# A change to a kernel

A Trainium2 kernel in raw Bass. Each change is traced through the code before it is run; then its result is given, and at the end why.

## The inputs

From the reference program:

~~~python
D_MODEL = 2048
BATCH = 1
SEQ = 256
DEPTH = 1
D_MIX = D_MODEL
CONV_WIDTH = D_MIX // 4
CONV_GROUPS = 4
CONV_GROUP_DIM = CONV_WIDTH // CONV_GROUPS
CONV_K = 3
ATTN_HEAD_DIM = 64
ATTN_HEADS = (D_MIX // 4) // ATTN_HEAD_DIM
ATTN_KV_HEADS = 2
ATTN_WIDTH = ATTN_HEADS * ATTN_HEAD_DIM
ATTN_KV_WIDTH = ATTN_KV_HEADS * ATTN_HEAD_DIM
WINDOW = 128
ATTN_BLOCK = 128
GDN_HEAD_DIM = 128
GDN_WIDTH = D_MIX - CONV_WIDTH - ATTN_WIDTH
GDN_HEADS = GDN_WIDTH // GDN_HEAD_DIM
GDN_CONV_K = 4
GDN_CHUNK = 64
D_FF = 4 * D_MODEL
EPS = 1e-6
IN_SPLITS = (CONV_WIDTH, CONV_WIDTH, CONV_WIDTH,
             ATTN_WIDTH, ATTN_KV_WIDTH, ATTN_KV_WIDTH,
             GDN_WIDTH, GDN_WIDTH, GDN_WIDTH, GDN_WIDTH,
             GDN_HEADS, GDN_HEADS)
D_IN = sum(IN_SPLITS)
kernel_name = "hybrid_parallel_heads_conv_swa_gdn"
_drawn_inputs = setup_inputs
def setup_inputs(seed: int = 0) -> dict:
    key = jax.random.key(seed)
    ks = jax.random.split(key, 18)
    f32 = jnp.float32
    def nrm(k, shape, scale):
        return jax.random.normal(k, shape, f32) * scale
    def gain(k, shape):
        return 1.0 + 0.05 * jax.random.normal(k, shape, f32)
    dt = jnp.exp(jax.random.uniform(ks[12], (DEPTH, GDN_HEADS), f32, math.log(1e-3), math.log(1e-1)))
    return {
        "x": nrm(ks[0], (BATCH, SEQ, D_MODEL), 1.0),
        "norm1_g": gain(ks[1], (DEPTH, D_MODEL)),
        "w_in": nrm(ks[2], (DEPTH, D_MODEL, D_IN), D_MODEL ** -0.5),
        "conv_w": nrm(ks[3], (DEPTH, CONV_K, CONV_WIDTH), CONV_K ** -0.5),
        "conv_out_g": gain(ks[4], (DEPTH, CONV_WIDTH)),
        "q_norm_g": gain(ks[5], (DEPTH, ATTN_HEAD_DIM)),
        "k_norm_g": gain(ks[6], (DEPTH, ATTN_HEAD_DIM)),
        "attn_sinks": nrm(ks[7], (DEPTH, ATTN_HEADS), 1.0),
        "attn_out_g": gain(ks[8], (DEPTH, ATTN_WIDTH)),
        "gdn_conv_w": nrm(ks[9], (DEPTH, GDN_CONV_K, 3 * GDN_WIDTH), GDN_CONV_K ** -0.5),
        "gdn_A_log": jnp.log(jax.random.uniform(ks[10], (DEPTH, GDN_HEADS), f32, 1.0, 16.0)),
        "gdn_dt_bias": dt + jnp.log(-jnp.expm1(-dt)),
        "gdn_norm_g": gain(ks[11], (DEPTH, GDN_HEAD_DIM)),
        "w_out": nrm(ks[13], (DEPTH, D_MIX, D_MODEL), D_MIX ** -0.5),
        "norm2_g": gain(ks[14], (DEPTH, D_MODEL)),
        "w_up": nrm(ks[15], (DEPTH, D_MODEL, D_FF), D_MODEL ** -0.5),
        "w_down": nrm(ks[16], (DEPTH, D_FF, D_MODEL), D_FF ** -0.5),
    }
def setup_inputs(seed=0):
    import zlib
    import numpy as np
    out = dict(_drawn_inputs(seed))
    spreads = {}
    factors = {'conv_out_g': 2.78, 'attn_sinks': 64.0, 'attn_out_g': 2.87, 'gdn_norm_g': 2.981}
    for name, (base, spread) in spreads.items():
        noise = np.random.default_rng([zlib.crc32(name.encode()), seed]).standard_normal(out[name].shape)
        drawn = base * np.exp(spread * noise) if base else spread * noise
        out[name] = __import__('jax').numpy.asarray(drawn.astype(out[name].dtype))
    for name, factor in factors.items():
        out[name] = (out[name] * factor).astype(out[name].dtype)
    return out
~~~

## The kernel

This version passes the check below. Parts that the changes do not touch are left out, as marked.

~~~python
from contextlib import ExitStack
from math import log
import concourse.bass as bass
from concourse import mybir
F32 = mybir.dt.float32
F32R = mybir.dt.float32r
ALU = mybir.AluOpType
ACT = mybir.ActivationFunctionType
AX_X = mybir.AxisListType.X
P = 128
EPS = 1e-6
NEG = -1e30
# ... lines 13 to 15 left out
def build(nc, x, norm1_g, w_in, conv_w, conv_out_g, q_norm_g, k_norm_g, attn_sinks, attn_out_g,
          gdn_conv_w, gdn_A_log, gdn_dt_bias, gdn_norm_g, w_out, norm2_g, w_up, w_down, out):
    S, D = x.shape[1], x.shape[2]
    FF = w_up.shape[2]
    MT = S // P
    KT = D // P
    NB = 512
    CT = NB // P
    KPC = 2
    CPB = KT // KPC
# ... lines 26 to 30 left out
    KV = 2
    HG, DG = gdn_A_log.shape[1], gdn_norm_g.shape[1]
# ... lines 33 to 41 left out
    BLOCKS = [("kv", AT_K), ("aq", AT_Q),
# ... lines 43 to 55 left out
    C_LOOP = C_MLP + CPB
    PER = CPB + NCB * CPG
# ... lines 58 to 61 left out
    assert PER % RING == 0 and C_LOOP % RING == 0
    A_KV = CPB + 1
    A_Q = 2 * CPB
# ... lines 65 to 74 stand in the diff
        def sb(name, shape, dt=F32):
            return ctx.enter_context(nc.sbuf_tensor(name, shape, dt))
        def sem(name):
# ... lines 78 to 81 left out
        x_sb = sb("x_sb", [P, MT, D])
# ... lines 83 to 87 left out
        tok = sb("tok", [P, MT, NB])
        fm_a = sb("fm_a", [P, CT, S])
        fm_b = sb("fm_b", [P, CT, S])
        buf = [sb(f"buf{i}", [P, 2 * NB]) for i in range(4)]
        buf += [x_sb[:, i // 2, (i % 2) * 2 * NB:(i % 2 + 1) * 2 * NB] for i in range(4)]
        half = [sb(f"half{i}", [P, NB]) for i in range(6)]
        ident = sb("ident", [P, P])
        ones = sb("ones", [P, P])
        ones_r = sb("ones_r", [P, P], F32R)
        pair_ones_r = sb("pair_ones_r", [P, P], F32R)
        upper = sb("upper", [P, P])
# ... lines 99 to 105 stand in the diff
        rows_b = half[0][0:56, P:2 * P]
        rows_n = half[0][0:KT, 2 * P:3 * P]
        cols_a = sb("cols_a", [P, 96])
        cols_b = sb("cols_b", [P, 56])
        heads_bc = sb("heads_bc", [P, 3, HG])
        ss = sb("ss", [P, MT, NCB])
        ssum = sb("ssum", [P, MT])
        rstd = sb("rstd", [P, MT])
        ba = sb("ba", [P, MT, BA])
        sc = [sb(f"sc{i}", [P, HG, MT]) for i in range(12)]
# ... lines 116 to 124 left out
        side = ctx.enter_context(nc.psum_tensor("side", [P, 4, NB], F32))
# ... lines 126 to 134 left out
        const_step = sem("const_step")
# ... lines 136 to 147 left out
        att_pT, att_pT1, att_pT0, att_o, att_oe, att_on = (sem(n) for n in (
            "att_pT", "att_pT1", "att_pT0", "att_o", "att_oe", "att_on"))
        cm_a, cm_prod, cm_first, cm_step, cm_out, cm_sq, cm_sum, cm_ln, cm_rs, cm_on = (sem(n) for n in (
            "cm_a", "cm_prod", "cm_first", "cm_step", "cm_out", "cm_sq", "cm_sum", "cm_ln", "cm_rs", "cm_on"))
        z_silu, z_prod = sem("z_silu"), sem("z_prod")
        ones_ready = sem("ones_ready")
        att_full, att_lo, cm_sqhi, cm_sqlo = (sem(n) for n in ("att_full", "att_lo", "cm_sqhi", "cm_sqlo"))
# ... lines 155 to 166 stand in the diff
            "hid_relu", "hid_turned", "hid_sq", "hid_hi", "hid_lo"))
        x_dram = x.rearrange("o (m p) d -> (o p) m d", p=P)
        out_dram = out.rearrange("o (m p) d -> (o p) m d", p=P)
# ... lines 170 to 177 left out
        def side_ps(i):
            return side[:, 2 * i:2 * i + 2].rearrange("p m n -> p (m n)")
        def tiles(t, n):
            return t.rearrange("p (a b) -> p a b", a=n)
        def over(t, n):
            return t.unsqueeze(1).to_broadcast([P, n, t.shape[1]])
# ... lines 184 to 186 left out
        vals = tiles(buf[1][:, NB:NB + MT * KV * DA], MT)
        p1 = tiles(buf[2][:], 4)
        p0 = tiles(half[0][:], 4)
        def turn_ps(which, j):
            if which == 0:
                return (side_ps(0), pair_ps(1), side_ps(1), side_ps(0))[j]
# ... lines 193 to 198 stand in the diff
        def block_ps(b):
            return side_ps(0) if b == NBLK - 1 else pair_ps(b % 2)
        def tap(b, k, t):
            first = {"gq": 0, "gk": HG, "gv": 2 * HG}[BLOCKS[b][0]]
            return k * GC_TILES + first + CT * ((b - 2) // 3) + t
        def raw_value(c):
            return 16 * (c // RING + 1) + 16 * min(c // RING + 1, CPB // RING)
        block = ctx.enter_context(nc.Block())
        @block.sync
        def _(sp):
# ... lines 209 to 253 left out
                             x_sb[:, :, n * NB:(n + 1) * NB]).then_inc(out_stored, 16)
            for m in range(MT):
# ... lines 256 to 262 stand in the diff
            def step(ins):
                steps[0] += 1
                ins.then_inc(const_step, 1)
                pool.wait_ge(const_step, steps[0])
            def where(t, base, pattern, mult, fill, op=ALU.is_ge):
                step(pool.affine_select(out=t, in_=t, compare_op=op, fill=fill, base=base,
                                        pattern=pattern, channel_multiplier=mult))
            step(pool.memset(ident[:], 1.0))
            where(ident[:], 0, [[-1, P]], 1, 0.0, ALU.is_equal)
            step(pool.memset(eps_col[:], EPS))
# ... lines 273 to 281 left out
            for i, v in enumerate((gdn_A_log, gdn_dt_bias, attn_sinks)):
                pool.dma_start(heads_bc[:, i], v[0].partition_broadcast(P)).then_inc(heads_loaded, 16)
            step(pool.memset(q_scale[:], -0.5 * log(DG)))
            step(pool.memset(ones[:], 1.0))
            step(pool.memset(upper[:], 1.0))
            where(upper[:], 0, [[1, P]], -1, 0.0)
            step(pool.memset(upper_add[:], 0.0))
            where(upper_add[:], 0, [[1, P]], -1, NEG)
            step(pool.memset(pair_ones[:], 0.0))
            step(pool.memset(pair_ones[0:DA, 0:DA], 1.0))
            step(pool.memset(pair_ones[DA:P, DA:P], 1.0))
# ... lines 293 to 307 stand in the diff
                if b == 0:
                    pool.wait_ge(att_on, 1)
                    pool.wait_ge(att_scores, KV)
                else:
                    pool.wait_ge(gdn_Y, 6 * b)
# ... lines 313 to 315 left out
            pool.wait_ge(att_oe, KV)
            square_of(buf[5], flat(fm_b[:]), att_full)
            squares_of_keys_and_queries(0)
            for b in range(2):
                h = slice(4 * b, 4 * b + 4)
                units = 2 * CT
                pool.wait_ge(gate_dve, 13)
                if b == 0:
                    pool.wait_ge(att_scores, KV)
                    pool.wait_ge(att_o, KV)
                else:
                    pool.wait_ge(gdn_Y, 6 * b)
# ... lines 328 to 348 stand in the diff
                else:
                    squares_of_keys_and_queries(1)
# ... lines 351 to 354 left out
        def _(act):
            def hi(loaded, slot, n=NB, used=None):
# ... lines 357 to 359 left out
                act.activation(w_hi[:, slot, :, 0:n], raw[:, slot, :, 0:n], ACT.Copy).then_inc(hi_ready, 1)
# ... lines 361 to 363 left out
            def inverse_root(ps, tmp, scale, waited, value, ln_sem, out_sem, bias=0.0):
                act.wait_ge(waited, value)
                act.activation(tmp, ps, ACT.Ln, scale=scale, bias=eps_col[:, 0:1]).then_inc(ln_sem, 1)
                act.wait_ge(ln_sem, value)
                act.activation(tmp, tmp, ACT.Exp, scale=-0.5, bias=bias).then_inc(out_sem, 1)
# ... lines 369 to 392 left out
            def mixed(order, first, src, gain, waited, value):
                act.wait_ge(waited, value)
                if gain is None:
                    act.activation(mix_hi[:, first:first + CT], src[:], ACT.Copy).then_inc(mix_hi_ready, 1)
# ... lines 397 to 401 left out
            def copy_block(b):
                act.wait_ge(chunk_done, after(b))
# ... lines 404 to 417 left out
            def side_work(c):
# ... lines 419 to 450 left out
                for kv in range(KV):
# ... lines 452 to 461 left out
                    if c == a + 6:
                        act.wait_ge(att_pT, kv + 1)
                        act.activation(buf[3][:], side_ps(0), ACT.Copy).then_inc(att_pT1, 1)
                    if c == a + 7:
                        act.wait_ge(att_o, kv + 1)
                        act.activation(fm_b[:, 2 * kv:2 * kv + 2].rearrange("p r (m q) -> p m r q", m=MT),
                                       side[:, 3].rearrange("p (m r q) -> p m r q", m=MT, r=2),
                                       ACT.Copy).then_inc(att_oe, 1)
                if c == A_NORM:
                    act.wait_ge(att_oe, KV)
# ... lines 472 to 499 left out
                if c == after(AT_CC) + 1:
                    act.wait_ge(blk_turned, AT_CC + 1)
                    act.activation(flat(fm_a[:]), pair_ps(AT_CC % 2), ACT.Copy).then_inc(cm_a, 1)
# ... lines 503 to 517 left out
                if c == after(AT_CB) + 5:
                    mixed(1, 0, fm_b, CO, cm_on, 1)
                for i in range(2):
                    b = AT_Z + i
                    if c == after(b) + 1:
                        act.wait_ge(blk_turned, b + 1)
# ... lines 524 to 536 stand in the diff
            def gdn(i, s):
                k_t, q_t, v_t = qkv[i]
                if s == 1:
                    if i:
                        act.wait_ge(gdn_on, i)
                    inverse_root(side_ps(0), buf[2][:], 1.0, gdn_sum, 2 * i + 1, gdn_ln, gdn_rs)
                if s == 2:
                    inverse_root(side_ps(1), buf[3][:], 1.0, gdn_sum, 2 * i + 2, gdn_ln, gdn_rs, bias=q_scale[:, 0:1])
                if s == 3:
                    act.wait_ge(gdn_grow, i + 1)
                    act.activation(tiles(half[0][:], CT),
                                   side_ps(0).rearrange("p (h m t) -> p h m t", h=CT, m=MT)[:, :, 1],
                                   ACT.Exp).then_inc(gdn_eg, 1)
# ... lines 550 to 582 stand in the diff
            hi_of(0)
            act.wait_ge(cols_ready, 1)
            for j in range(2):
                piece(0, j)
                hi_of(j + 1)
            act.wait_ge(const_step, 3)
            for c in range(C_LOOP):
                if c < CPB or c >= C_OUT:
# ... lines 591 to 605 left out
            def square_hidden(value):
                act.wait_ge(hid_turned, value)
                act.activation(flat(fm_a[:]), side_ps(1), ACT.Square).then_inc(hid_sq, 1)
            def hidden_hi(value):
                act.wait_ge(hid_sq, value)
                act.activation(mix_hi[:, 0:CT], fm_a[:], ACT.Copy).then_inc(hid_hi, 1)
            relu(C_LOOP)
            square_hidden(1)
            def turn(it, last=False):
                for s in range(PER):
# ... lines 616 to 624 left out
                    if last and s == CPB + 5:
                        act.wait_ge(hid_sq, FB)
                        act.activation(mix_hi[:, CT:2 * CT], fm_a[:], ACT.Copy).then_inc(hid_hi, 1)
# ... lines 628 to 633 left out
        def _(dve):
            def lo(ready, slot, n=NB):
                dve.wait_ge(hi_ready, ready)
                dve.tensor_tensor(w_lo[:, slot, :, 0:n], raw[:, slot, :, 0:n],
                                  w_hi[:, slot, :, 0:n].bitcast(F32), ALU.subtract).then_inc(lo_ready, 1)
# ... lines 639 to 641 left out
            def square(which, n):
# ... lines 643 to 650 left out
                dve.tensor_tensor_reduce(fm_a[:, 2:4].rearrange("p a b -> p (a b)"), cols, cols, 1.0, 0.0,
                                         ALU.mult, ALU.add, ss[:, 1, n:n + 1]).then_inc(ss_dve, 1)
            def sum_of_squares(which):
                dve.wait_ge(ss_act, NCB * (which + 1))
                dve.wait_ge(ss_dve, NCB * (which + 1))
                dve.tensor_reduce(ssum[:], ss[:], AX_X, ALU.add).then_inc(ssum_ready, 1)
            def piece(which, j):
                ps = turn_ps(which, j)
                for t in range(CT):
                    k = CT * j + t
                    if t % KPC == 0:
                        dve.wait_ge(h_hi_ready, which * CPB + k // KPC + 1)
# ... lines 663 to 667 left out
            def mixed(order, first, src, gain):
                dve.wait_ge(mix_hi_ready, order + 1)
                if gain is None:
                    dve.tensor_tensor(mix_lo[:, first:first + CT], src[:],
                                      mix_hi[:, first:first + CT].bitcast(F32), ALU.subtract).then_inc(mix_lo_ready, 1)
# ... lines 673 to 677 left out
            def add_group(done, pair, n):
                dve.wait_ge(chunk_done, done)
                cols = x_sb[:, :, n * NB:(n + 1) * NB]
                dve.tensor_tensor(cols, main[:, pair], cols, ALU.add).then_inc(group_added, 1)
# ... lines 682 to 689 left out
            def side_work(c):
# ... lines 691 to 705 left out
                if c == A_KV + 2:
                    dve.wait_ge(att_rs, 1)
                    dve.scalar_tensor_tensor(att_k, pair_ps(0)[:, 0:NB], cols_b[:, KG:KG + 1], buf[4][:, 0:NB],
                                             ALU.mult, ALU.mult).then_inc(att_qk, 1)
# ... lines 710 to 739 left out
                if c == A_Q + 2:
                    dve.wait_ge(att_rs, 2)
                    dve.scalar_tensor_tensor(buf[0][:], pair_ps(1), cols_b[:, QG:QG + 1], buf[4],
                                             ALU.mult, ALU.mult).then_inc(att_qk, 1)
                    dve.wait_ge(att_qk, 2)
                    dve.engine_nop().then_inc(pair_free, 1)
                for kv in range(KV):
# ... lines 747 to 757 left out
                    if c == a + 2:
# ... lines 759 to 765 left out
                        dve.tensor_scalar(nmx[:], mxs[:], -1.0, None, ALU.mult).then_inc(att_nm, 1)
# ... lines 767 to 772 left out
                    if c == a + 4:
                        dve.wait_ge(att_exp, kv + 1)
                        dve.tensor_tensor(dsum[:], den[:], es[:], ALU.add).then_inc(att_den, 1)
# ... lines 776 to 779 left out
                        dve.tensor_tensor(p0, p0, along(rden[:, 4:8], P), ALU.mult).then_inc(att_p, 1)
                    if c == a + 6:
                        dve.wait_ge(att_pT, kv + 1)
                        dve.tensor_copy(half[1][:], side[:, 2]).then_inc(att_pT0, 1)
                if c == A_NORM + 1:
# ... lines 785 to 787 left out
                    dve.tensor_tensor(rest, buf[5], rounded.bitcast(F32), ALU.subtract).then_inc(att_lo, 1)
                if c == A_NORM + 2:
                    dve.wait_ge(att_rs, 3)
                    dve.tensor_tensor(flat(fm_b[:]), flat(fm_b[:]), buf[4], ALU.mult).then_inc(att_on, 1)
# ... lines 792 to 811 left out
                if c == after(AT_CX) + 1:
                    dve.wait_ge(blk_turned, AT_CX + 1)
                    dve.wait_ge(cm_a, 1)
                    dve.tensor_tensor(flat(fm_a[:]), pair_ps(AT_CX % 2), flat(fm_a[:]), ALU.mult).then_inc(cm_prod, 1)
# ... lines 816 to 831 left out
                if c == after(AT_CB) + 1:
                    dve.wait_ge(blk_turned, AT_CB + 1)
                    dve.wait_ge(cm_step, 2)
                    dve.tensor_tensor(flat(fm_b[:]), pair_ps(AT_CB % 2), flat(fm_b[:]), ALU.mult).then_inc(cm_out, 1)
                if c == after(AT_CB) + 2:
# ... lines 837 to 839 left out
                    dve.tensor_tensor(rest, flat(fm_a[:]), rounded.bitcast(F32), ALU.subtract).then_inc(cm_sqlo, 1)
                if c == after(AT_CB) + 4:
                    dve.wait_ge(cm_rs, 1)
                    dve.engine_nop().then_inc(pair_free, 1)
                    dve.tensor_tensor(flat(fm_b[:]), flat(fm_b[:]), flat(tok[:]), ALU.mult).then_inc(cm_on, 1)
                if c == after(AT_CB) + 5:
                    mixed(1, 0, fm_b, CO)
                for i in range(2):
                    b = AT_Z + i
                    if b == NBLK - 1 and c == after(b):
                        dve.wait_ge(blk_copied, NBLK)
                        dve.engine_nop().then_inc(pair_free, 1)
                    if c == after(b) + 2:
                        dve.wait_ge(z_silu, i + 1)
                        if b < NBLK - 1:
                            dve.engine_nop().then_inc(pair_free, 1)
                        dve.wait_ge(gdn_on, i + 1)
# ... lines 857 to 862 stand in the diff
                h = slice(4 * i, 4 * i + 4)
                if s == 0:
                    for n in range(2):
# ... lines 866 to 868 left out
                        dve.tensor_tensor(rest, (buf[4], buf[0][:])[n], rounded.bitcast(F32), ALU.subtract).then_inc(gdn_sqlo, 1)
                if s == 2:
                    dve.wait_ge(gdn_rs, 2 * i + 1)
                    dve.tensor_tensor(flat(k_t[:]), flat(k_t[:]), buf[2][:], ALU.mult).then_inc(gdn_kn, 1)
                if s == 3:
                    dve.wait_ge(gdn_rs, 2 * i + 2)
                    dve.tensor_tensor(flat(q_t[:]), flat(q_t[:]), buf[3][:], ALU.mult).then_inc(gdn_qn, 1)
                    dve.wait_ge(gdn_eg, i + 1)
                    if i == 0:
                        dve.wait_ge(att_scores, KV)
                    else:
                        dve.wait_ge(gdn_Y, 6 * i)
                    dve.tensor_tensor(tiles(buf[0][:], units), tiles(side_ps(0), units), over(upper_add[:], units),
                                      ALU.add).then_inc(gdn_rm, 1)
                if s == 4:
# ... lines 884 to 886 left out
                    dve.tensor_tensor(buf[3][:], side_ps(1), flat(k_t[:]), ALU.mult).then_inc(gdn_kb, 1)
                if s == 5:
                    dve.wait_ge(gdn_vT, i + 1)
                    dve.tensor_tensor(tiles(buf[6], units), tiles(side_ps(0), units), along(flat(beta[:, h]), P),
                                      ALU.mult).then_inc(gdn_vb, 1)
# ... lines 892 to 894 left out
                    dve.tensor_tensor(tiles(half[1][:], CT), kb, tiles(half[0][:], CT), ALU.mult).then_inc(gdn_kbe, 1)
                    dve.tensor_tensor(tiles(half[2][:], CT), q_t[:, :, P:S], tiles(half[0][:], CT),
                                      ALU.mult).then_inc(gdn_kbe, 1)
                if s == 6:
                    dve.wait_ge(gdn_gram, i + 1)
                    dve.wait_ge(gdn_dec, i + 1)
                    dve.tensor_tensor(buf[4], side_ps(1), buf[0][:], ALU.mult).then_inc(gdn_AT, 1)
                if s == 7:
                    dve.wait_ge(gdn_qk, i + 1)
                    dve.tensor_tensor(buf[5], side_ps(0), buf[0][:], ALU.mult).then_inc(gdn_QKT, 1)
                if s == 8:
                    dve.wait_ge(gdn_ktok, i + 1)
# ... lines 907 to 936 stand in the diff
            dve.wait_ge(cols_turned, 1)
            dve.tensor_copy(cols_b[:, N1:N1 + KT], main[:, 0, 0, 0:KT]).then_inc(cols_ready, 1)
# ... lines 939 to 942 left out
            for c in range(C_LOOP):
                if c < CPB or c >= C_OUT:
# ... lines 945 to 954 left out
            def hidden_lo(value):
                dve.wait_ge(hid_hi, value)
                dve.tensor_tensor(mix_lo[:, 0:CT], fm_a[:], mix_hi[:, 0:CT].bitcast(F32),
                                  ALU.subtract).then_inc(hid_lo, 1)
            def turn(it, last=False):
                for s in range(PER):
# ... lines 961 to 966 left out
                    if last and s == CPB + 6:
                        dve.wait_ge(hid_hi, FB)
                        dve.tensor_tensor(mix_lo[:, CT:2 * CT], fm_a[:], mix_hi[:, CT:2 * CT].bitcast(F32),
                                          ALU.subtract).then_inc(hid_lo, 1)
# ... lines 971 to 979 left out
            for m in range(MT):
                cols = x_sb[:, m, D - NB:D]
                dve.tensor_tensor(cols, main[:, (G_MLP + NCB) % 2, m], cols, ALU.add).then_inc(group_added, 1)
        @block.tensor
        def _(pe):
# ... lines 985 to 999 left out
            def turn_piece(which, j):
# ... lines 1001 to 1004 left out
                else:
# ... lines 1006 to 1008 left out
                    if j > 1:
                        pe.wait_ge(h_lo_ready, CPB + CPG * (j - (j == 2)))
# ... lines 1011 to 1045 left out
            def side_work(c):
# ... lines 1047 to 1054 left out
                if c == 6:
                    pe.wait_ge(h_lo_ready, 3 * CPG)
                    pe.wait_ge(rows_loaded, 16 * 9)
                    pe.transpose(side[:, 3, 0:NROWS_B], rows_b[0:NROWS_B, :],
                                 ident[0:NROWS_B, 0:NROWS_B]).then_inc(cols_turned, 1)
                    pe.wait_ge(convw_loaded, 16)
                    pe.transpose(side[:, 3, P:P + 96], rows_a, ident[0:96, 0:96]).then_inc(cols_turned, 1)
                if c == A_KV + 1:
                    pe.wait_ge(att_sq, 1)
                    pe.wait_ge(const_step, N_CONST)
# ... lines 1065 to 1070 left out
                if c == A_Q + 1:
                    pe.wait_ge(att_sq, 2)
                    pe.wait_ge(att_rs, 1)
                    sums(side_ps(0), pair_ones, buf[4]).then_inc(att_sum, 1)
                for kv in range(KV):
# ... lines 1076 to 1099 left out
                    if c == a + 6:
# ... lines 1101 to 1111 left out
                        ins.then_inc(att_o, 1)
                if c == A_NORM + 1:
                    pe.wait_ge(att_lo, 1)
                    pe.wait_ge(ones_ready, 1)
                    split_sums(side_ps(0), pair_ones_r, *sq_parts(3)).then_inc(att_sum, 1)
                for i in range(2):
                    gdn(i, c - GDN_START[i])
                if c == after(AT_CB) + 2:
                    pe.wait_ge(cm_sqlo, 1)
                    split_sums(pair_ps(AT_CB % 2), ones_r, *sq_parts(3)).then_inc(cm_sum, 1)
            def gdn(i, s):
                k_t, q_t, v_t = qkv[i]
                units = [(h, m) for h in range(CT) for m in range(MT)]
                def unit(t, h, m):
# ... lines 1126 to 1131 stand in the diff
                    if i:
                        pe.wait_ge(gdn_oln, i)
                    pe.wait_ge(gdn_sqlo, 2 * i + 1)
                    split_sums(side_ps(0), ones_r, *sq_parts(2)).then_inc(gdn_sum, 1)
                    pe.wait_ge(gdn_sqlo, 2 * i + 2)
                    split_sums(side_ps(1), ones_r, *sq_parts(3)).then_inc(gdn_sum, 1)
                if s == 2:
                    pe.wait_ge(gate_dve, 13)
                    pe.wait_ge(gdn_ln, 2 * i + 1)
                    for h, m in units:
                        ins = pe.transpose(unit(side_ps(0), h, m), column(gcum, h, m), ident[:])
# ... lines 1143 to 1154 left out
                if s == 5:
                    pe.wait_ge(gdn_kb, i + 1)
                    for h, m in units:
                        ins = pe.matmul(unit(side_ps(1), h, m), k_t[:, h, m * P:(m + 1) * P],
                                        unit(buf[3], h, m), start=True, stop=True)
                    ins.then_inc(gdn_gram, 1)
                if s == 6:
                    pe.wait_ge(gdn_vb, i + 1)
                    pe.wait_ge(gdn_qn, i + 1)
                    for h, m in units:
                        ins = pe.matmul(unit(side_ps(0), h, m), k_t[:, h, m * P:(m + 1) * P],
                                        q_t[:, h, m * P:(m + 1) * P], start=True, stop=True)
                    ins.then_inc(gdn_qk, 1)
                if s == 7:
                    pe.wait_ge(gdn_AT, i + 1)
# ... lines 1170 to 1222 stand in the diff
                    for h in range(CT):
# ... lines 1224 to 1249 stand in the diff
            turn_piece(0, 0)
            pe.wait_ge(norm1_loaded, 16)
            pe.transpose(main[:, 0, 0, 0:KT], rows_n, ident[0:KT, 0:KT]).then_inc(cols_turned, 1)
            turn_piece(0, 1)
            pe.wait_ge(cols_ready, 1)
            for c in range(C_OUT):
                b, k = c // CPB, c % CPB
# ... lines 1257 to 1282 left out
            for k in range(CPB):
                pe.wait_ge(h_lo_ready, CPB + max(k + 1, 2 * CPG))
# ... lines 1285 to 1323 left out
~~~

## The check

Each version is built for the chip and then run in the instruction-level simulator with its race detector on. The run must end, and the outputs must be finite and agree with the reference within bounds. A version can fail by a data race, a semaphore race, a deadlock, NaN or inf, wrong values, a read of memory that it has not written, or a refusal by the build. The simulator fills memory that was never written with NaN and refuses most reads of bytes that still belong to an earlier tile. The race detector takes semaphore waits and drains, with what follows from them, as order. Queue order serves between TensorE's matmuls and transposes, except in the row-tile case below; on another engine it does not order a compute instruction's write after an earlier compute instruction's read, whatever the distance. It also counts as data races, when nothing orders them, two engines on one PSUM bank and 32-partition quadrant, reads included; two matmuls from different row tiles of one tiling mode into one bank and quadrant; and two Pool instructions in which different Q7 cores both read or both write the same 16 partitions, the cores being counted from each operand's start partition. A wait on an engine's compute instruction covers its earlier compute instructions. Most reads of SBUF or PSUM bytes last written under another tensor's name are refused, padding included.

## Change 1, to the kernel above

~~~diff
--- before.py
+++ after.py
@@ -65,10 +65,9 @@
     A_HEADS = A_Q + 3
     A_STEPS = 8
     A_NORM = A_HEADS + KV * A_STEPS
-    GDN_START = [5 * CPB + 6, 5 * CPB + 6 + 28]
+    GDN_START = [5 * CPB + 6, 5 * CPB + 6 + 29]
     SILU_AT = [5 * CPB + 2, 8 * CPB + 2]
     LEVELS = 7
-    HP = P // 2
     def after(b):
         return CPB * (b + 1)
     with ExitStack() as ctx:
@@ -99,7 +98,8 @@
         pair_ones = sb("pair_ones", [P, P])
         upper_add = sb("upper_add", [P, P])
         band = sb("band", [P, 2 * P])
-        level = sb("level", [P, LEVELS - 1, P])
+        joins = sb("joins", [P, LEVELS, P])
+        halves = sb("halves", [P, LEVELS - 1, P])
         eps_col = sb("eps_col", [P, 1])
         q_scale = sb("q_scale", [P, 1])
         rows_a = half[0][0:96, 0:P]
@@ -155,12 +155,12 @@
         mix_hi_ready, mix_lo_ready = sem("mix_hi_ready"), sem("mix_lo_ready")
         (gdn_sq, gdn_sqhi, gdn_sqlo, gdn_sum, gdn_ln, gdn_rs, gdn_kn, gdn_qn, gdn_grow, gdn_brow, gdn_rm, gdn_rm2,
          gdn_eg, gdn_dec, gdn_kb, gdn_vT, gdn_vb, gdn_kbe, gdn_gram, gdn_qk, gdn_AT, gdn_QKT, gdn_ktok,
-         gdn_kdec, gdn_tmp, gdn_MT0, gdn_Mps, gdn_M0, gdn_Al, gdn_Y, gdn_Ysb, gdn_upd, gdn_M, gdn_MTps, gdn_MT, gdn_MTlast,
+         gdn_kdec, gdn_Ab, gdn_comb, gdn_combT, gdn_part0, gdn_inv, gdn_half, gdn_invT, gdn_turned, gdn_Al, gdn_Y, gdn_Ysb, gdn_upd, gdn_MT,
          gdn_v0ps, gdn_v0, gdn_Sps, gdn_S, gdn_o0, gdn_kSps, gdn_r1, gdn_v1ps, gdn_v1, gdn_o1ps, gdn_o1,
          gdn_osq, gdn_osqhi, gdn_osqlo, gdn_osum, gdn_oln, gdn_ors, gdn_on) = (sem("gdn_" + n) for n in (
             "sq", "sqhi", "sqlo", "sum", "ln", "rs", "kn", "qn", "grow", "brow", "rm", "rm2",
             "eg", "dec", "kb", "vT", "vb", "kbe", "gram", "qk", "AT", "QKT", "ktok",
-            "kdec", "tmp", "MT0", "Mps", "M0", "Al", "Y", "Ysb", "upd", "M", "MTps", "MT", "MTlast",
+            "kdec", "Ab", "comb", "combT", "part0", "inv", "half", "invT", "turned", "Al", "Y", "Ysb", "upd", "MT",
             "v0ps", "v0", "Sps", "S", "o0", "kSps", "r1", "v1ps", "v1", "o1ps", "o1",
             "osq", "osqhi", "osqlo", "osum", "oln", "ors", "on"))
         hid_relu, hid_turned, hid_sq, hid_hi, hid_lo = (sem(n) for n in (
@@ -193,6 +193,15 @@
             return (side_ps(1), side_ps(0), side_ps(1), side_ps(1))[j]
         def turn_slot(n):
             return C_LAST_QUAD + CPG * n + CPG + (1 if n < NCB - 1 else 2)
+        comb = buf[2][:, 0:NB]
+        y_sb = buf[2][:, NB:2 * NB]
+        inv = buf[3][:, 0:NB]
+        inv_part = buf[3][:, NB:2 * NB]
+        inv_turned = half[0][:]
+        def part(l):
+            return buf[1][:, (l % 2) * NB:(l % 2 + 1) * NB]
+        def token_tile(t, m):
+            return t.rearrange("p (h m t) -> p h m t", h=CT, m=MT)[:, :, m]
         def sq_parts(quad):
             quad_tiles = slice(CT * quad, CT * (quad + 1))
             return flat(mix_hi[:, quad_tiles]), flat(mix_lo[:, quad_tiles])
@@ -256,7 +265,7 @@
                 sp.wait_ge(group_added, G_MLP + NCB * FB + m)
                 sp.dma_start(out_dram[:, m, D - NB:D], x_sb[:, m, D - NB:D]).then_inc(out_stored, 16)
             sp.wait_ge(out_stored, 16 * (NCB - 1 + MT))
-        N_CONST = 16 + 3 * (LEVELS - 1)
+        N_CONST = 16 + 5 * LEVELS + 3 * (LEVELS - 1)
         @block.gpsimd
         def _(pool):
             steps = [0]
@@ -293,15 +302,22 @@
             step(pool.memset(band[:], 0.0))
             where(band[:, 0:P], -1, [[1, P]], -1, NEG)
             where(band[:, P:2 * P], 0, [[-1, P]], 1, NEG)
-            step(pool.memset(level[:], 0.0))
-            for l in range(LEVELS - 1):
+            for l in range(LEVELS):
                 w = 2 ** l
-                blocks = level[:, l].rearrange("p (n h w) -> p n h w", h=2, w=w)
-                step(pool.memset(blocks[:, :, 1, :], 1.0))
                 n = P // (2 * w)
-                upper_half = blocks[:, :, 1, :]
-                where(upper_half, 0, [[-2 * w, n], [0, w]], 1, 0.0)
-                where(upper_half, w - 1, [[2 * w, n], [0, w]], -1, 0.0)
+                step(pool.memset(joins[:, l], 1.0))
+                blocks = joins[:, l].rearrange("p (n h w) -> p n h w", h=2, w=w)
+                for j in range(2):
+                    first = (1 - j) * w
+                    where(blocks[:, :, j, :], -first, [[-2 * w, n], [0, w]], 1, 0.0)
+                    where(blocks[:, :, j, :], first + w - 1, [[2 * w, n], [0, w]], -1, 0.0)
+            for l in range(1, LEVELS):
+                w = 2 ** l
+                n = P // (2 * w)
+                step(pool.memset(halves[:, l - 1], 1.0))
+                blocks = halves[:, l - 1].rearrange("p (n h w) -> p n h w", h=2, w=w)
+                where(blocks[:, :, 0, :], 0, [[-2 * w, n], [-1, w]], 1, 0.0)
+                where(blocks[:, :, 1, :], w, [[2 * w, n], [1, w]], -1, 0.0)
             def square_of(dst, src, out_sem):
                 pool.tensor_tensor(dst, src, src, ALU.mult).then_inc(out_sem, 1)
             def squares_of_keys_and_queries(b):
@@ -328,21 +344,16 @@
                 pool.wait_ge(gdn_rm, b + 1)
                 pool.tensor_tensor(tiles(buf[0][:], units), tiles(buf[0][:], units),
                                    along(flat(gcum[:, h]), P), ALU.subtract).then_inc(gdn_rm2, 1)
-                pool.wait_ge(gdn_AT, b + 1)
-                pool.tensor_tensor(tiles(buf[1][:], units), tiles(buf[4], units),
-                                   over(level[:, 0], units), ALU.mult).then_inc(gdn_tmp, 1)
-                pool.wait_ge(gdn_tmp, b + 1)
-                pool.tensor_tensor(tiles(buf[7], units), over(ident[:], units),
-                                   tiles(buf[1][:], units), ALU.subtract).then_inc(gdn_MT0, 1)
-                for l in range(1, LEVELS - 1):
-                    if l == 1:
-                        pool.wait_ge(gdn_MT0, b + 1)
-                    elif l == 2:
-                        pool.wait_ge(gdn_QKT, b + 1)
-                    else:
+                pool.wait_ge(gdn_comb, b + 1)
+                if b == 1:
+                    pool.wait_ge(gdn_osqlo, b)
+                for l in range(1, LEVELS):
+                    if l == 2:
+                        pool.wait_ge(gdn_inv, LEVELS * b + 1)
+                    elif l > 2:
                         pool.wait_ge(gdn_Y, 6 * b + l - 2)
-                    pool.tensor_tensor(tiles(buf[l % 2][:], units), tiles(buf[4], units),
-                                       over(level[:, l], units), ALU.mult).then_inc(gdn_Al, 1)
+                    pool.tensor_tensor(tiles(part(l), CT), tiles(comb, CT), over(joins[:, l], CT),
+                                       ALU.mult).then_inc(gdn_Al, 1)
                 if b == 1:
                     pool.wait_ge(cm_out, 1)
                     square_of(flat(fm_a[:]), flat(fm_b[:]), cm_sq)
@@ -524,13 +535,13 @@
                         if i == 1:
                             act.wait_ge(mix_lo_ready, 3)
                         act.activation(flat(fm_a[:]), block_ps(b), ACT.Silu).then_inc(z_silu, 1)
-                    if c == after(b) - (3, 1)[i]:
+                    if c == after(b) - (3, 0)[i]:
                         act.preload_act_table_set(SILU)
                     if c == after(b) + 2 + 3 * i:
                         act.preload_act_table_set(LN_EXP)
                     if c == after(b) + 3:
                         mixed(2 + i, 2 * CT + CT * i, fm_a, None, z_prod, i + 1)
-                if c == GDN_START[1] + 26:
+                if c == GDN_START[1] + 27:
                     act.wait_ge(gdn_o1ps, 2)
                     act.wait_ge(gdn_r1, 2)
                     act.dma_start(x_sb[:], x_dram).then_inc(x_back, 16)
@@ -550,33 +561,23 @@
                 if s == 5:
                     act.wait_ge(gdn_rm2, i + 1)
                     act.activation(buf[0][:], buf[0][:], ACT.Exp).then_inc(gdn_dec, 1)
-                if s == 9:
-                    act.wait_ge(gdn_Mps, i + 1)
-                    act.wait_ge(gdn_kbe, 2 * i + 2)
-                    act.activation(buf[3][:], side_ps(0), ACT.Copy).then_inc(gdn_M0, 1)
                 for l in range(1, LEVELS):
                     if s == 8 + 2 * l:
-                        if l > 1:
-                            act.wait_ge(gdn_MTps, 5 * i + l - 1)
-                            act.activation(buf[7], side_ps(1), ACT.Copy).then_inc(gdn_MT, 1)
                         act.wait_ge(gdn_Y, 6 * i + l)
-                        if l < LEVELS - 1:
-                            act.activation(buf[2][:], side_ps(0), ACT.Copy).then_inc(gdn_Ysb, 1)
-                        else:
-                            act.activation(buf[2][HP:P, 0:NB], side[HP:P, 0], ACT.Copy).then_inc(gdn_Ysb, 1)
-                if s == 22:
+                        act.activation(y_sb, side[:, 0], ACT.Copy).then_inc(gdn_Ysb, 1)
+                if s == 23:
                     act.wait_ge(gdn_v0ps, i + 1)
                     act.activation(half[4][:], side[:, 0], ACT.Copy).then_inc(gdn_v0, 1)
-                if s == 25:
+                if s == 26:
                     act.wait_ge(gdn_v1ps, i + 1)
                     act.activation(half[4][:], side[:, 0], ACT.Copy).then_inc(gdn_v1, 1)
-                if s == 26:
+                if s == 27:
                     act.wait_ge(gdn_o1ps, i + 1)
                     act.activation(q_t[:, :, P:S], tiles(side[:, 1], CT), ACT.Copy).then_inc(gdn_o1, 1)
                     act.wait_ge(gdn_o1, i + 1)
                     act.wait_ge(gdn_o0, i + 1)
                     act.activation(sq_parts(3 * i)[0], flat(q_t[:]), ACT.Square).then_inc(gdn_osqhi, 1)
-                if s == 28:
+                if s == 29:
                     inverse_root(side_ps(1), buf[2][:], 1.0 / DG, gdn_osum, i + 1, gdn_oln, gdn_ors)
             act.dma_start(rows_n, norm1_g.rearrange("o (t n) -> (o t) n", n=P)).then_inc(norm1_loaded, 16)
             act.preload_act_table_set(LN_EXP)
@@ -857,6 +858,10 @@
                         dve.tensor_tensor(flat(fm_a[:]), flat(fm_a[:]), flat(qkv[i][1][:]), ALU.mult).then_inc(z_prod, 1)
                     if c == after(b) + 3:
                         mixed(2 + i, 2 * CT + CT * i, fm_a, None)
+            def half_of_inverse(i, l):
+                dve.wait_ge(gdn_inv, LEVELS * i + l)
+                dve.tensor_tensor(tiles(inv_part, CT), tiles(inv, CT), over(halves[:, l - 1], CT),
+                                  ALU.mult).then_inc(gdn_half, 1)
             def gdn(i, s):
                 k_t, q_t, v_t = qkv[i]
                 units = 2 * CT
@@ -907,30 +912,56 @@
                     dve.wait_ge(gate_act, 3)
                     dve.tensor_tensor(tiles(half[3][:], CT), tiles(side[:, 2], CT), along(kdecay[:, h], P),
                                       ALU.mult).then_inc(gdn_kdec, 1)
+                    dve.wait_ge(gdn_Ab, i + 1)
+                    dve.wait_ge(gdn_AT, i + 1)
+                    dve.tensor_tensor(tiles(comb, CT), token_tile(buf[4], 0), tiles(side[:, 3], CT),
+                                      ALU.add).then_inc(gdn_comb, 1)
+                if s == 9:
+                    if i == 0:
+                        dve.wait_ge(const_step, N_CONST)
+                        dve.wait_ge(att_o, KV)
+                    else:
+                        dve.wait_ge(gdn_osqlo, i)
+                    dve.wait_ge(gdn_combT, i + 1)
+                    dve.tensor_tensor(tiles(part(0), CT), tiles(side[:, 0], CT), over(joins[:, 0], CT),
+                                      ALU.mult).then_inc(gdn_part0, 1)
+                    dve.wait_ge(gdn_part0, i + 1)
+                    dve.wait_ge(gdn_kbe, 2 * i + 2)
+                    dve.tensor_tensor(tiles(inv, CT), over(ident[:], CT), tiles(part(0), CT),
+                                      ALU.subtract).then_inc(gdn_inv, 1)
+                    half_of_inverse(i, 1)
                 for l in range(1, LEVELS):
+                    if s == 8 + 2 * l:
+                        dve.wait_ge(gdn_invT, LEVELS * i + l)
+                        dve.tensor_tensor(tiles(inv_turned, CT), tiles(side[:, 1], CT), over(halves[:, l - 1], CT),
+                                          ALU.mult).then_inc(gdn_turned, 1)
                     if s == 9 + 2 * l:
                         dve.wait_ge(gdn_upd, 6 * i + l)
+                        dve.wait_ge(gdn_half, 6 * i + l)
+                        dve.tensor_tensor(inv, inv, side[:, 2], ALU.subtract).then_inc(gdn_inv, 1)
                         if l < LEVELS - 1:
-                            if l == 1:
-                                dve.wait_ge(gdn_M0, i + 1)
-                            dve.tensor_tensor(buf[3][:], buf[3][:], side_ps(1), ALU.subtract).then_inc(gdn_M, 1)
-                        else:
-                            dve.tensor_scalar(tiles(buf[7], units)[0:HP, :, HP:P], tiles(side[:, 2], units)[0:HP],
-                                              -1.0, None, ALU.mult).then_inc(gdn_MTlast, 1)
-                if s == 23:
+                            half_of_inverse(i, l + 1)
+                if s == 22:
+                    dve.wait_ge(gdn_invT, LEVELS * (i + 1))
+                    dve.wait_ge(gdn_inv, LEVELS * (i + 1))
+                    dve.tensor_tensor(token_tile(buf[7], 0), tiles(side[:, 1], CT), over(upper[:], CT),
+                                      ALU.mult).then_inc(gdn_MT, 1)
+                    dve.tensor_tensor(token_tile(buf[7], 1), tiles(inv, CT), over(upper[:], CT),
+                                      ALU.mult).then_inc(gdn_MT, 1)
+                if s == 24:
                     dve.wait_ge(gdn_Sps, i + 1)
                     dve.tensor_copy(half[5][:], side[:, 1]).then_inc(gdn_S, 1)
                     dve.tensor_copy(q_t[:, :, 0:P], tiles(side[:, 2], CT)).then_inc(gdn_o0, 1)
-                if s == 24:
+                if s == 25:
                     dve.wait_ge(gdn_kSps, i + 1)
                     vb = buf[6].rearrange("p (h m t) -> p h m t", h=CT, m=MT)[:, :, 1]
                     dve.tensor_tensor(tiles(half[0][:], CT), vb, tiles(side[:, 3], CT), ALU.subtract).then_inc(gdn_r1, 1)
-                if s == 27:
+                if s == 28:
                     dve.wait_ge(gdn_osq, i + 1)
                     dve.wait_ge(gdn_osqhi, i + 1)
                     rounded, rest = sq_parts(3 * i)
                     dve.tensor_tensor(rest, buf[1][:], rounded.bitcast(F32), ALU.subtract).then_inc(gdn_osqlo, 1)
-                if s == 28:
+                if s == 29:
                     dve.wait_ge(gdn_ors, i + 1)
                     dve.scalar_tensor_tensor(flat(q_t[:]), flat(q_t[:]), cols_b[:, GN:GN + 1], buf[2][:],
                                              ALU.mult, ALU.mult).then_inc(gdn_on, 1)
@@ -1126,6 +1157,10 @@
                     return t[:, (2 * h + m) * P:(2 * h + m + 1) * P]
                 def head(t, h):
                     return t[:, h * P:(h + 1) * P]
+                def turn_inverse():
+                    for h in range(CT):
+                        ins = pe.transpose(head(side[:, 1], h), head(inv, h), ident[:])
+                    ins.then_inc(gdn_invT, 1)
                 def column(t, h, m):
                     return t[:, 4 * i + h, m:m + 1].to_broadcast([P, P])
                 if s == 0:
@@ -1170,53 +1205,44 @@
                     for h in range(CT):
                         ins = pe.transpose(head(side[:, 2], h), k_t[:, h, 0:P], ident[:])
                     ins.then_inc(gdn_ktok, 1)
+                    for h in range(CT):
+                        ins = pe.transpose(head(side[:, 3], h), unit(buf[4], h, 1), ident[:])
+                    ins.then_inc(gdn_Ab, 1)
                 if s == 8:
-                    pe.wait_ge(gdn_MT0, i + 1)
+                    pe.wait_ge(gdn_comb, i + 1)
                     pe.wait_ge(gdn_QKT, i + 1)
-                    for h, m in units:
-                        ins = pe.transpose(unit(side_ps(0), h, m), unit(buf[7], h, m), ident[:])
-                    ins.then_inc(gdn_Mps, 1)
+                    for h in range(CT):
+                        ins = pe.transpose(head(side[:, 0], h), head(comb, h), ident[:])
+                    ins.then_inc(gdn_combT, 1)
                 for l in range(1, LEVELS):
                     if s == 7 + 2 * l:
-                        if l == 1:
-                            pe.wait_ge(gdn_M0, i + 1)
-                        else:
-                            pe.wait_ge(gdn_M, 5 * i + l - 1)
-                            for h, m in units:
-                                ins = pe.transpose(unit(side_ps(1), h, m), unit(buf[3], h, m), ident[:])
-                            ins.then_inc(gdn_MTps, 1)
-                        if l < LEVELS - 1:
-                            pe.wait_ge(gdn_Al, 5 * i + l)
-                            for h, m in units:
-                                ins = pe.matmul(unit(side_ps(0), h, m), unit(buf[l % 2], h, m), unit(buf[3], h, m),
-                                                start=True, stop=True)
-                        else:
-                            for u, (h, m) in enumerate(units):
-                                ins = pe.matmul(side[HP:P, 0, u * HP:(u + 1) * HP], unit(buf[4], h, m)[0:HP, HP:P],
-                                                unit(buf[3], h, m)[0:HP, 0:HP], start=True, stop=True)
+                        pe.wait_ge(gdn_inv, LEVELS * i + l)
+                        turn_inverse()
+                        pe.wait_ge(gdn_half, 6 * i + l)
+                        pe.wait_ge(gdn_Al, 6 * i + l)
+                        for h in range(CT):
+                            ins = pe.matmul(head(side[:, 0], h), head(part(l), h), head(inv_part, h),
+                                            start=True, stop=True)
                         ins.then_inc(gdn_Y, 1)
                     if s == 8 + 2 * l:
                         if l == 1:
                             pe.wait_ge(gdn_kdec, i + 1)
-                        else:
-                            pe.wait_ge(gdn_MT, 5 * i + l - 1)
+                        pe.wait_ge(gdn_turned, 6 * i + l)
                         pe.wait_ge(gdn_Ysb, 6 * i + l)
-                        if l < LEVELS - 1:
-                            for h, m in units:
-                                ins = pe.matmul(unit(side_ps(1), h, m), unit(buf[7], h, m), unit(buf[2], h, m),
-                                                start=True, stop=True)
-                        else:
-                            for u, (h, m) in enumerate(units):
-                                ins = pe.matmul(side[0:HP, 2, u * HP:(u + 1) * HP], buf[2][HP:P, u * HP:(u + 1) * HP],
-                                                unit(buf[7], h, m)[HP:P, HP:P], start=True, stop=True)
+                        for h in range(CT):
+                            ins = pe.matmul(head(side[:, 2], h), head(inv_turned, h), head(y_sb, h),
+                                            start=True, stop=True)
                         ins.then_inc(gdn_upd, 1)
                 if s == 21:
-                    pe.wait_ge(gdn_MTlast, i + 1)
+                    pe.wait_ge(gdn_inv, LEVELS * (i + 1))
+                    turn_inverse()
+                if s == 22:
+                    pe.wait_ge(gdn_MT, 2 * (i + 1))
                     for h in range(CT):
                         ins = pe.matmul(head(side[:, 0], h), unit(buf[7], h, 0), unit(buf[6], h, 0),
                                         start=True, stop=True)
                     ins.then_inc(gdn_v0ps, 1)
-                if s == 22:
+                if s == 23:
                     pe.wait_ge(gdn_v0, i + 1)
                     for h in range(CT):
                         pe.matmul(head(side[:, 1], h), head(half[3], h), head(half[4], h), start=True, stop=True)
@@ -1224,26 +1250,26 @@
                         ins = pe.matmul(head(side[:, 2], h), head(half[4], h), unit(buf[5], h, 0),
                                         start=True, stop=True)
                     ins.then_inc(gdn_Sps, 1)
-                if s == 23:
+                if s == 24:
                     pe.wait_ge(gdn_S, i + 1)
                     for h in range(CT):
                         ins = pe.matmul(head(side[:, 3], h), head(half[1], h), head(half[5], h),
                                         start=True, stop=True)
                     ins.then_inc(gdn_kSps, 1)
-                if s == 24:
+                if s == 25:
                     pe.wait_ge(gdn_r1, i + 1)
                     for h in range(CT):
                         ins = pe.matmul(head(side[:, 0], h), unit(buf[7], h, 1), head(half[0], h),
                                         start=True, stop=True)
                     ins.then_inc(gdn_v1ps, 1)
-                if s == 25:
+                if s == 26:
                     pe.wait_ge(gdn_v1, i + 1)
                     for h in range(CT):
                         pe.matmul(head(side[:, 1], h), head(half[5], h), head(half[2], h), start=True, stop=False)
                         ins = pe.matmul(head(side[:, 1], h), head(half[4], h), unit(buf[5], h, 1),
                                         start=False, stop=True)
                     ins.then_inc(gdn_o1ps, 1)
-                if s == 27:
+                if s == 28:
                     pe.wait_ge(gdn_osqlo, i + 1)
                     split_sums(side_ps(1), ones_r, *sq_parts(3 * i)).then_inc(gdn_osum, 1)
             pe.wait_ge(const_step, 2)
~~~

### Trace

1. Hunks in order.
- GDN_START[1] moves from +28 to +29; HP goes.
- `level` (6 x 128 fp32) is replaced by `joins` (7) and `halves` (6).
- The semaphore list is renamed.
- New views: comb and y_sb in buf[2], inv and inv_part in buf[3], inv_turned in half[0], part(l) in buf[1].
- N_CONST becomes `16 + 5 * LEVELS + 3 * (LEVELS - 1)`.
- Pool mask building is rewritten.
- Pool level products go from 8 units to 4 heads.
- The ACT table preload for i=1 and the x reload move by one.
- ACT copies only bank 0 to y_sb; its steps 22 to 28 shift.
- DVE forms comb, part(0), inv, halves, updates and buf[7].
- PE adds gdn_Ab, combT and turn_inverse, and uses banks 0 to 3 of `side`.

2. Masks. For l=0, w=1, n=64: j=1 keeps p in [2n, 2n], columns 2n+1; j=0 keeps p = 2n+1, columns 2n. For l=6, w=64, n=1: columns 64..127 keep rows 0..63, and columns 0..63 keep rows 64..127. In `halves`, first-half columns keep p >= column and second-half columns keep p <= column. Each `where` follows a memset over all of its bytes.

3. Does comb's diagonal spoil the result? `upper_add` keeps f >= p, so AT has a diagonal, and comb holds two of them. Every `joins` level excludes the diagonal, and only part(l) and combT times `joins[:, 0]` consume comb. Closed.

4. Algebra. comb has A0^T above and A1 below the diagonal. combT has A0 below, so inv = I - part(0) holds M0 below and M1^T above. Y = part^T @ inv_part gives A0_21 M0_11 below and A1^T_12 M1^T_22 above. inv_turned^T supplies M0_22 and M1^T_11, so `inv - side[:, 2]` is the correct block step. At the end inv^T upper is M0^T (tile 0) and inv upper is M1^T (tile 1), as `token_tile(buf[7], 0/1)` takes them. The values are right.

5. PSUM. At s=7 PE writes bank 3. DVE read side_ps(1) for AT, and PE waited on gdn_AT at the head of s=7. At s=8 banks 0 and 1 are freed by `pe.wait_ge(gdn_QKT, i + 1)`. At s=9 bank 1 is written after gdn_inv, and bank 0 after gdn_half, which follows DVE's read of combT. Bank 2 at s=10 waits for gdn_kdec; for l=2 it is behind gdn_inv 2, which read bank 2. Bank 1 is rewritten only after upd l-1, which waited on gdn_turned. Closed.

6. SBUF. Pool's part(1) waits gdn_comb, and at b=1 gdn_osqlo, for buf[1]. part(2) overwrites part(0) behind gdn_inv 7b+1. part(3) waits gdn_Y 6b+1. y_sb at level l is written after gdn_Y l, which follows upd l-1 in PE order. inv_turned is rewritten after gdn_invT l, which follows gdn_inv l and so upd l-1. inv takes buf[3] after gdn_kbe and the gram. Counts: Al 6, inv 7, half 6, turned 6, invT 7 and MT 2 per block, all as waited. Closed.

7. Constants. Every `step` raises const_step by 1. Does the new total match N_CONST? First the passing version:
- ident memset, ident where, eps: 3.
- q_scale, ones, upper, upper where, upper_add, its where, three pair_ones: 9, making 12.
- band memset and two wheres: 15.
- `step(pool.memset(level[:], 0.0))`: 16.
- 6 levels x 3 = 18, making 34.
The old N_CONST is 16 + 3*6 = 34, exactly equal. The 16 thus includes the single memset of `level`.

8. The new version. Up to band: 15. The diff removes `step(pool.memset(level[:], 0.0))` and puts no single step in its place. `joins`: per l one memset and 2 x 2 wheres = 5, times 7 = 35. `halves`: one memset and two wheres = 3, times 6 = 18. Total 15 + 35 + 18 = 68. N_CONST is 16 + 35 + 18 = 69.

9. Can anything supply the 69th? Printed increments of const_step occur only in `step`, and later Pool work increments other semaphores. Lines 273 to 281 are left out; a step there could fill the gap. Printed steps alone already match the old constant exactly, and a hidden one would have made that constant short. The printed lines support 68.

10. Who waits? `pe.wait_ge(const_step, N_CONST)` stands in PE side_work at c == A_KV + 1 = CPB + 2 = 10. With the value stuck at 68, PE stops there. No later matmul increments chunk_done or att_sum, so ACT stops in inverse_root and DVE at att_rs. DVE's own `dve.wait_ge(const_step, N_CONST)` at s == 9 would also never pass. Pool has no step left after the masks.

11. Remaining places. SBUF growth is 13 x 512 - 6 x 512 = 3584 bytes per partition; the total cannot be formed, since allocations are left out. Pool operands are all in SBUF. DVE instructions read at most one PSUM tensor each, and the writes into `side` come from PE. The second block ends at GDN_START[1] + 29 = 104; C_OUT is in unseen lines. The ACT preload shift only affects which set is active, and a function that the active set lacks gets its set loaded anyway.

12. Weighing. Algebra, banks and buffers close. The step count does not: one memset went and the literal 16 stayed, leaving a wait for 69 against 68 increments. It would be met on every schedule, early in the attention side work. The doubt left is a step in the unseen Pool lines. The forecast is a hang.

Verdict before the run: it deadlocks (chance of passing: 30 in 100).

### Result

The version deadlocked.

~~~text
DeadlockException: Deadlock detected!
simulate(): machine quiescent with 52 timeline(s) still parked — deadlock:
  core 0 I-1786: parked on SemWait { wait: SyncWait { sync_type: semaphore, id: 141, ant_name: Some("att_rs"), wait_mode: sem_ge_imm, wait_value: Some(1), wait_reg: None }, receive_overhead_ns: 7 }
  core 0 I-2913: parked on SemWait { wait: SyncWait { sync_type: semaphore, id: 117, ant_name: Some("const_step"), wait_mode: sem_ge_imm, wait_value: Some(69), wait_reg: None }, receive_overhead_ns: 29 }
[cut]
~~~

## Trying a fix

Steps 7 to 10 found this: the message's `const_step` wait for 69 (I-2913) is the N_CONST wait, against 68 printed increments; the `att_rs` wait for 1 (I-1786) follows from it. The stale literal 16 must become 15; the rest of the message is cut.

~~~diff
--- before.py
+++ after.py
@@ -266,5 +266,5 @@
                 sp.dma_start(out_dram[:, m, D - NB:D], x_sb[:, m, D - NB:D]).then_inc(out_stored, 16)
             sp.wait_ge(out_stored, 16 * (NCB - 1 + MT))
-        N_CONST = 16 + 5 * LEVELS + 3 * (LEVELS - 1)
+        N_CONST = 15 + 5 * LEVELS + 3 * (LEVELS - 1)
         @block.gpsimd
         def _(pool):
~~~

N_CONST becomes 15 + 35 + 18 = 68, the last mask's increment, so the waits on PE and DVE pass only after all masks. Nothing is added to memory. The remaining risk is a fault hidden behind the early stop: Pool's `cm_sq` now follows a wait for `gdn_Y` 6 * b + 4, one level later than before, and its place against left-out waits cannot be checked. The traced buffers and banks close, so a pass is likely. Chance of passing: 80 in 100.

The patched version passed the check.

The pass shows that Pool's increments reach 68, and the deadlock shows that they stay below 69, so lines 273 to 281 add no step. It also shows that the ordering risk around `cm_sq` did not stop the simulated run; the patched version was not run on a chip. The patch cures the fault: the waits of PE and DVE still follow the last mask step. It gives up no part of the change. The two printed waits for the full count read `N_CONST`, and the printed waits for 2 and 3 count the first steps, which the change leaves alone, so no other printed literal needs mending.

## Why change 1 failed

The rule, from the code and confirmed by the message, is that a wait above the total of all increments never ends. Before the change the literal 16 counted the single memset of `level`, so constant and steps agreed at 34. A chip would hang too: the debugging page of the Trainium skill lists unsatisfiable semaphore waits among the usual causes of a hang. No chip run was made.

The trace in hindsight. The trace's forecast was right. Steps 7 and 8 decided it, and step 10 placed the stop at c = 10; the parked waits fit it, though the message does not name their lines.

Step 9 rested on left-out lines 273 to 281. The deadlock and then the pass settle that doubt. Step 11 left `C_OUT` and the SBUF total open and took the ACT table preload on trust. The deadlocked run got past the build but ended before the second block. The patched version keeps all of these, as well as the algebra, bank and buffer orders of steps 4 to 6, and passes. That is a simulator result only. The trace named no second fault, and none showed.

To carry over. When a change removes or adds steps that raise a counted semaphore, recount every increment, including single ones outside loops, against each count that is waited for.
